# A change to a kernel

A Trainium2 kernel in Tile for eight cores. Each change is traced through the code before it is run; then its result is given, and at the end why.

## The inputs

From the reference program:

~~~python
D_MODEL = 1024
BATCH = 1
SEQ = 512
DEPTH = 1
HEAD_DIM = 64
N_Q_HEADS = D_MODEL // HEAD_DIM
N_KV_HEADS = N_Q_HEADS // 4
D_CONV = D_MODEL
CONV_WIDTH = 3
WINDOW = 128
BLOCK = 128
D_FF = ((8 * D_MODEL // 3 + 127) // 128) * 128
EPS = 1e-6
SPLITS = [D_CONV, D_CONV, D_CONV,
          N_Q_HEADS * HEAD_DIM, N_KV_HEADS * HEAD_DIM, N_KV_HEADS * HEAD_DIM,
          D_MODEL, D_MODEL]
D_IN = sum(SPLITS)
kernel_name = "hybrid_gated_conv_swa_encoder_block"
_drawn_inputs = setup_float32
def setup_float32(seed: int = 0) -> dict:
    key = jax.random.key(0)
    ks = jax.random.split(key, 16)
    nrm = jax.random.normal
    f32 = jnp.float32
    L, D = DEPTH, D_MODEL
    return {
        "x": nrm(ks[0], (BATCH, SEQ, D), f32),
        "c": nrm(ks[1], (BATCH, D), f32),
        "w_ada": nrm(ks[2], (L, D, 6 * D), f32) * (0.5 * D ** -0.5),
        "b_ada": nrm(ks[3], (L, 6 * D), f32) * 0.01,
        "norm1_gain": 1.0 + 0.02 * nrm(ks[4], (L, D), f32),
        "w_in": nrm(ks[5], (L, D, D_IN), f32) * D ** -0.5,
        "conv_w": nrm(ks[6], (L, CONV_WIDTH, D_CONV), f32) * CONV_WIDTH ** -0.5,
        "q_gain": 1.0 + 0.02 * nrm(ks[7], (L, HEAD_DIM), f32),
        "k_gain": 1.0 + 0.02 * nrm(ks[8], (L, HEAD_DIM), f32),
        "sink": 0.5 * nrm(ks[9], (L, N_Q_HEADS), f32),
        "w_o": nrm(ks[10], (L, D, D), f32) * D ** -0.5,
        "norm2_gain": 1.0 + 0.02 * nrm(ks[11], (L, D), f32),
        "w_up": nrm(ks[12], (L, D, 2 * D_FF), f32) * D ** -0.5,
        "ffn_conv_w": nrm(ks[13], (L, CONV_WIDTH, D_FF), f32) * CONV_WIDTH ** -0.5,
        "ffn_conv_b": 0.01 * nrm(ks[14], (L, D_FF), f32),
        "w_down": nrm(ks[15], (L, D_FF, D), f32) * D_FF ** -0.5,
    }
def setup_float32(seed=0):
    import zlib
    import numpy as np
    out = dict(_drawn_inputs(seed))
    spreads = {}
    factors = {'b_ada': 4.606,
     'norm1_gain': 7.692,
     'q_gain': 200.0,
     'k_gain': 200.0,
     'sink': 8.0,
     'norm2_gain': 64.0,
     'ffn_conv_b': 200.0}
    for name, (base, spread) in spreads.items():
        noise = np.random.default_rng([zlib.crc32(name.encode()), seed]).standard_normal(out[name].shape)
        drawn = base * np.exp(spread * noise) if base else spread * noise
        out[name] = __import__('jax').numpy.asarray(drawn.astype(out[name].dtype))
    for name, factor in factors.items():
        out[name] = (out[name] * factor).astype(out[name].dtype)
    return out
def setup_inputs():
    return {k: jnp.asarray(v).astype(jnp.bfloat16) for k, v in setup_float32(0).items()}
~~~

## The kernel

This version passes the check below.

~~~python
import numpy as np
import ml_dtypes
from concourse import mybir
import concourse.bass as bass
ALL = ("core_a", "core_b", "hbm")
def input_shard_spec():
    return {
        "conv_w": (None, None, ALL),
        "sink": (None, ALL),
        "ffn_conv_w": (None, None, ALL),
        "ffn_conv_b": (None, ALL),
    }
def kernel(tc, ins, outs):
    nc = tc.nc
    bf = mybir.dt.bfloat16
    f32 = mybir.dt.float32
    A = mybir.AluOpType
    F = mybir.ActivationFunctionType
    EPS = 1e-6
    G8 = [list(range(8))]
    x, w_ada, w_in = ins["x"][0], ins["w_ada"][0], ins["w_in"][0]
    w_o, w_up, w_down = ins["w_o"][0], ins["w_up"][0], ins["w_down"][0]
    out = outs[0][0]
    q = np.arange(128)[:, None]
    j = np.arange(384)[None, :]
    dist = np.abs(q + 128 - j)
    nd = np.where(dist <= 128, -dist.astype(np.float32), np.float32(-1e32))
    sel = np.zeros((128, 128), np.float32)
    sel[0:64, 0:64] = sel[0:64, 64:128] = np.eye(64)
    cst_d = nc.inline_tensor(np.concatenate([np.eye(128, dtype=np.float32), sel, nd], 1).astype(ml_dtypes.bfloat16), name="cst")
    slopes = (2.0 ** (-8.0 * np.arange(1, 17) / 16)).astype(np.float32).reshape(8, 2)
    sl_d = nc.inline_tensor(slopes, name="slopes")
    def after(inst, dep):
        tc.add_manual_dep(inst.ins, dep.ins.name,
                          mybir.DependencyInfo(mybir.DependencyClass.Sync, mybir.DependencyReason.DATA),
                          reason="keep the DMA queues free for the exchange")
    with tc.sbuf_pool(name="sb", bufs=1) as P, tc.psum_pool(name="ps", bufs=1) as PS, \
            tc.sbuf_pool(name="wk", bufs=2) as W:
        def bank(tag, shape=(128, 512), dt=f32):
            return PS.tile(list(shape), dt, name=tag, tag=tag, bufs={"mm": 3, "sc": 2, "pT": 1, "oT": 1, "sm": 1}[tag])
        mod1 = P.tile([128, 8, 2], f32, name="mod1")
        mod2 = P.tile([128, 8, 4], f32, name="mod2")
        zr = P.tile([128, 8, 64], bf, name="zr")
        hp = [P.tile([128, 2, 8, 64], bf, name=f"hp{i}") for i in range(4)]
        r2a = P.tile([128, 8, 64], f32, name="r2a")
        actr = [P.tile([128, 8, 64], bf, name=f"actr{i}") for i in range(3)]
        fing = [P.tile([128, 8, 256], bf, name=f"fing{i}") for i in range(2)]
        bufs = [mod1, mod2, zr, r2a] + hp + actr + fing
        with tc.collective(replica_groups=G8, sems=13, shared_outs=[b[:] for b in bufs]) as cc, \
                tc.manual_schedule():
            sem = iter(cc.sems)
            def send(dst, src, how, pattern):
                s = next(sem)
                inc = cc.remote_dma_broadcast_einops(dst[:], src, remote_sem=s, **{how: pattern})
                trig = cc.last_trigger
                cc.wait_inc(s, inc, acquire=[dst[:]])
                return trig
            ld = nc.sync.dma_start
            gd = nc.gpsimd.dma_start
            xt = [P.tile([128, 1024], bf, name=f"xt{t}", tag=f"xtam{t}") for t in range(4)]
            prA = P.tile([8, 128], bf, name="prA")
            prN = P.tile([16, 128], bf, name="prN")
            prQ = P.tile([8, 128], bf, name="prQ")
            prB = P.tile([32, 128], bf, name="prB")
            cst = P.tile([128, 640], bf, name="cst_sb")
            ident, sel2, negd = cst[:, 0:128], cst[0:64, 128:256], cst[:, 256:640]
            wada1 = P.tile([128, 8, 256], bf, name="wada1")
            nc.scalar.dma_start(out=prA[0:8, :], in_=ins["c"][0].rearrange("(k p) -> k p", p=128))
            ld(out=xt[0][:], in_=x[0:128, :])
            nc.scalar.dma_start(out=cst[:, 0:256], in_=cst_d[:, 0:256])
            pid = nc.sync.partition_id()
            ld(out=prN[8:10, :], in_=ins["b_ada"][0, bass.ds(pid * 256, 256)].rearrange("(k p) -> k p", p=128))
            ld(out=wada1[:], in_=w_ada[:, bass.ds(pid * 256, 256)].rearrange("(k p) c -> p k c", p=128))
            nc.scalar.dma_start(out=prN[0:8, :], in_=ins["norm1_gain"][0].rearrange("(k p) -> k p", p=128))
            for t in range(1, 4):
                ld(out=xt[t][:], in_=x[t * 128:(t + 1) * 128, :])
            pidg = nc.gpsimd.partition_id()
            for i, nm in enumerate(("q_gain", "k_gain")):
                gd(out=prQ[i:i + 1, :].rearrange("p (h c) -> p h c", h=2), in_=ins[nm][0:1, :].unsqueeze(1).to_broadcast([1, 2, 64]))
            gd(out=prQ[2:5, :], in_=ins["conv_w"][0])
            SEC = {"q": 3072, "cc": 1024, "cu": 2048, "cb": 0, "ga": 4608, "gb": 5632}
            win = {}
            def load_win(nm):
                win[nm] = P.tile([128, 8, 128], bf, name="w_" + nm)
                return ld(out=win[nm][:], in_=w_in[:, bass.ds(pid * 128 + SEC[nm], 128)].rearrange("(k p) c -> p k c", p=128))
            load_win("q")
            ld(out=cst[:, 256:640], in_=cst_d[:, 256:640])
            nc.vector.memset(prB[:], 0.0)
            eps = P.tile([128, 1], f32, name="eps")
            nc.vector.memset(eps[:], EPS)
            ones = P.tile([128, 512], bf, name="ones")
            nc.vector.memset(ones[:], 1.0)
            oblk = P.tile([128, 128], bf, name="oblk")
            nc.vector.memset(oblk[:], 0.0)
            nc.vector.memset(oblk[0:64, 0:64], 1.0)
            nc.vector.memset(oblk[64:128, 64:128], 1.0)
            nc.scalar.preload_act_table_set("natural_log_exp_and_others")
            wps = bank("sm")
            for _ in range(7):
                nc.tensor.matmul(wps[:], lhsT=ones[:, 0:128], rhs=ones[:], start=True, stop=True)
            xT = P.tile([128, 8, 512], bf, name="xT")
            ss = P.tile([128, 8], f32, name="ss")
            rs = P.tile([128, 4], f32, name="rs")
            def squares(t):
                sq = W.tile([128, 1024], bf, name="sq")
                nc.scalar.activation(sq[:, 0:512], xt[t][:, 0:512], F.Square, accum_out=ss[:, 2 * t:2 * t + 1])
                nc.vector.tensor_tensor_reduce(sq[:, 512:1024], xt[t][:, 512:1024], xt[t][:, 512:1024], 1.0, 0.0, A.mult, A.add, ss[:, 2 * t + 1:2 * t + 2])
                nc.vector.tensor_tensor(ss[:, 2 * t:2 * t + 1], ss[:, 2 * t:2 * t + 1], ss[:, 2 * t + 1:2 * t + 2], op=A.add)
                nc.scalar.activation(rs[:, t:t + 1], ss[:, 2 * t:2 * t + 1], F.Ln, scale=1.0 / 1024, bias=eps[:])
                nc.scalar.activation(rs[:, t:t + 1], rs[:, t:t + 1], F.Exp, scale=-0.5)
            def norm(t):
                xn = W.tile([128, 1024], bf, name="xn")
                nc.vector.tensor_scalar(xn[:], xt[t][:], rs[:, t:t + 1], None, op0=A.mult)
                tp = bank("mm", (128, 8, 128), bf)
                for k in range(8):
                    nc.tensor.transpose(tp[:, k, :], xn[:, k * 128:(k + 1) * 128], ident)
                return tp
            def evac(t, tp):
                nc.vector.tensor_copy(xT[:, 0:4, t * 128:(t + 1) * 128], tp[:, 0:4, :])
                nc.scalar.copy(xT[:, 4:8, t * 128:(t + 1) * 128], tp[:, 4:8, :])
            def warm(k):
                for _ in range(k):
                    nc.tensor.matmul(wps[:], lhsT=ones[:, 0:128], rhs=ones[:], start=True, stop=True)
            prAT = P.tile([128, 18], f32, name="prAT")
            cact = P.tile([128, 8], bf, name="cact")
            pps = bank("sc", (128, 32), bf)
            nc.tensor.transpose(pps[:, 0:8], prA[:], cst[0:8, 0:8])
            pn = bank("sc", (128, 32), bf)
            nc.tensor.transpose(pn[:, 0:10], prN[0:10, :], cst[0:10, 0:10])
            squares(0)
            nc.vector.tensor_copy(prAT[:, 0:8], pps[:, 0:8])
            ce = P.tile([128, 8], f32, name="ce")
            nc.scalar.activation(ce[:], prAT[:, 0:8], F.Exp, scale=-1.0)
            nc.vector.tensor_copy(prAT[:, 8:18], pn[:, 0:10])
            nc.vector.tensor_scalar(ce[:], ce[:], 1.0, None, op0=A.add)
            nc.vector.reciprocal(ce[:], ce[:])
            nc.vector.tensor_tensor(cact[:], ce[:], prAT[:, 0:8], op=A.mult)
            tp0 = norm(0)
            evac(0, tp0)
            def matvec(wt, n, bada, name):
                ps = bank("sc")
                for jj in range(n):
                    for k in range(8):
                        nc.tensor.matmul(ps[:, jj:jj + 1], lhsT=wt[:, k, jj * 128:(jj + 1) * 128], rhs=cact[:, k:k + 1],
                                         start=(k == 0), stop=(k == 7))
                ms = P.tile([128, n], f32, name=name)
                return ms, nc.vector.tensor_tensor(ms[:], ps[:, 0:n], bada, op=A.add)
            ms1, ms1_op = matvec(wada1, 2, prAT[:, 16:18], "ms1")
            t_mod1 = send(mod1, ms1[:], "repeat", "R p f -> S p R f")
            squares(1)
            tp1 = norm(1)
            squares(2)
            evac(1, tp1)
            warm(3)
            tp2 = norm(2)
            squares(3)
            evac(2, tp2)
            warm(3)
            evac(3, norm(3))
            sinkb = P.tile([128, 2], bf, name="sinkb")
            slp = P.tile([128, 2], f32, name="slp")
            gd(out=slp[:], in_=sl_d[bass.ds(pidg, 1), :].to_broadcast([128, 2]))
            gd(out=sinkb[:], in_=ins["sink"][0:1, :].to_broadcast([128, 2]))
            gd(out=prB[0:8, :], in_=ins["norm2_gain"][0].rearrange("(k p) -> k p", p=128))
            gd(out=prB[8:12, :], in_=ins["b_ada"][0, bass.ds(pidg * 512 + 2048, 512)].rearrange("(k p) -> k p", p=128))
            for jj in range(3):
                n = 128 if jj < 2 else 96
                gd(out=prB[12 + 3 * jj:15 + 3 * jj, 0:n], in_=ins["ffn_conv_w"][0, :, 128 * jj:128 * jj + n])
            gd(out=prB[21:23, :], in_=ins["ffn_conv_b"][0, 0:256].rearrange("(k p) -> k p", p=128))
            gd(out=prB[23:24, 0:96], in_=ins["ffn_conv_b"][0:1, 256:352])
            kvo = (pid // 2) * 64
            wkv = P.tile([128, 8, 2, 64], bf, name="w_kv")
            for r in range(2):
                d = ld(out=wkv[:, :, r, :], in_=w_in[:, bass.ds(kvo + 4096 + 256 * r, 64)].rearrange("(k p) c -> p k c", p=128))
                after(d, ms1_op)
            for nm in ("gb", "cc", "cu", "ga", "cb"):
                load_win(nm)
            wada2 = P.tile([128, 8, 512], bf, name="wada2")
            ld(out=wada2[:], in_=w_ada[:, bass.ds(pid * 512 + 2048, 512)].rearrange("(k p) c -> p k c", p=128))
            xo = P.tile([64, 1024], bf, name="xo")
            ld(out=xo[:], in_=x[bass.ds(pid * 64, 64), :])
            wo = P.tile([128, 8, 1024], bf, name="wo")
            for i in range(4):
                ld(out=wo[:, 2 * i:2 * i + 2, :], in_=w_o[i * 256:(i + 1) * 256, :].rearrange("(k p) c -> p k c", p=128))
            wua = P.tile([128, 8, 352], bf, name="wua")
            wug = P.tile([128, 8, 352], bf, name="wug")
            for wt, o in ((wua, 0), (wug, 2816)):
                for i in range(2):
                    ld(out=wt[:, 4 * i:4 * i + 4, :], in_=w_up[i * 512:(i + 1) * 512, bass.ds(pid * 352 + o, 352)].rearrange("(k p) c -> p k c", p=128))
            wd = [P.tile([128, 8, 1024], bf, name=f"wd{i}") for i in range(3)]
            wdv = w_down.rearrange("(r f) c -> f r c", r=8)
            chunks = []
            def load_wd(i, gate_op):
                jj, r = i // 8, i % 8
                n = 128 if jj < 2 else 96
                d = ld(out=wd[jj][:n, r, :], in_=wdv[jj * 128:jj * 128 + n, r, :])
                if gate_op is not None:
                    after(d, gate_op)
                chunks.append(d)
            for i in range(8):
                load_wd(i, chunks[-3] if i > 2 else None)
            m1 = mod1[:].rearrange("p r j -> p (r j)")
            a1 = P.tile([128, 8], f32, name="a1")
            nc.vector.scalar_tensor_tensor(a1[:], m1[:, 8:16], 1.0, prAT[:, 8:16], op0=A.add, op1=A.mult)
            hT = xT
            for k in range(8):
                if k in (2, 5, 7):
                    nc.scalar.activation(hT[:, k, :], xT[:, k, :], F.Identity, scale=a1[:, k:k + 1], bias=m1[:, k:k + 1])
                else:
                    nc.vector.tensor_scalar(hT[:, k, :], xT[:, k, :], a1[:, k:k + 1], m1[:, k:k + 1], op0=A.mult, op1=A.add)
            def proj_mm(ps, lhs, ks=range(8)):
                for k in ks:
                    nc.tensor.matmul(ps[:], lhsT=lhs(k), rhs=hT[:, k, :], start=(k == 0), stop=(k == 7))
            def wl(nm):
                return lambda k: win[nm][:, k, :]
            ppq = bank("pT", (128, 32), bf)
            nc.tensor.transpose(ppq[:, 0:5], prQ[0:5, :], cst[0:5, 0:5])
            prQT = P.tile([128, 5], f32, name="prQT")
            nc.vector.tensor_copy(prQT[:], ppq[:, 0:5])
            cwf = prQT[:, 2:5]
            qkg = P.tile([128, 1], f32, name="qkg")
            nc.vector.scalar_tensor_tensor(qkg[:], prQT[:, 0:1], 0.125, prQT[:, 1:2], op0=A.mult, op1=A.mult)
            nsink = P.tile([128, 2], f32, name="nsink")
            nc.vector.tensor_scalar(nsink[:], sinkb[:], -1.0, None, op0=A.mult)
            bias = P.tile([128, 2, 384], f32, name="bias")
            for h in range(2):
                nc.vector.tensor_scalar(bias[:, h, :], negd, slp[:, h:h + 1], None, op0=A.mult)
            sbs = {}
            for n in range(3):
                w = 384 if n else 256
                sbs[n] = P.tile([128, 2, 385], f32, name=f"sbs{n}")
                nc.gpsimd.tensor_copy(sbs[n][:, :, w], nsink[:])
            sbs[3] = sbs[0]
            qps = bank("mm")
            proj_mm(qps, wl("q"))
            sqq = W.tile([128, 512], bf, name="sqt")
            nc.scalar.activation(sqq[:], qps[:], F.Square)
            kps = bank("mm")
            kvl = lambda k: wkv[:, k, :, :]
            proj_mm(kps, kvl, range(0, 4))
            qss = bank("sc")
            nc.tensor.matmul(qss[:], lhsT=oblk[:], rhs=sqq[:], start=True, stop=True)
            proj_mm(kps, kvl, range(4, 8))
            def rstd(pss):
                r = W.tile([128, 512], f32, name="rqk")
                nc.scalar.activation(r[:], pss[:], F.Ln, scale=1.0 / 64, bias=eps[:])
                nc.scalar.activation(r[:], r[:], F.Exp, scale=-0.5)
                return r
            rq = rstd(qss)
            qn = P.tile([128, 512], bf, name="qn")
            nc.vector.scalar_tensor_tensor(qn[:], qps[:], qkg[:], rq[:], op0=A.mult, op1=A.mult)
            sqk = W.tile([128, 512], bf, name="sqt")
            nc.scalar.activation(sqk[0:64, :], kps[0:64, :], F.Square)
            kvs = P.tile([128, 512], bf, name="kvs")
            nc.vector.tensor_copy(kvs[:], kps[:])
            gbp = bank("mm")
            proj_mm(gbp, wl("gb"), range(0, 4))
            kss = bank("sc")
            nc.tensor.matmul(kss[:], lhsT=ones[0:64, 0:128], rhs=sqk[0:64, :], start=True, stop=True)
            kd = bank("sc")
            nc.tensor.matmul(kd[:], lhsT=sel2, rhs=kvs[0:64, :], start=True, stop=True)
            vps = bank("pT", (128, 4, 64), bf)
            for t in range(4):
                nc.tensor.transpose(vps[:, t, :], kvs[64:128, t * 128:(t + 1) * 128], cst[64:128, 64:128])
            proj_mm(gbp, wl("gb"), range(4, 8))
            rk = rstd(kss)
            nc.scalar.preload_act_table(F.Tanh)
            vt = P.tile([128, 4, 64], bf, name="vt")
            nc.vector.tensor_copy(vt[:], vps[:])
            kn = P.tile([128, 512], bf, name="kn")
            nc.vector.tensor_tensor(kn[:], kd[:], rk[:], op=A.mult)
            st = {}
            def scores(n):
                k0, k1 = max(0, n - 1), min(3, n + 1)
                nk = k1 - k0 + 1
                w = nk * 128
                off = (k0 - (n - 1)) * 128
                m = W.tile([128, 2], f32, name="m")
                den = W.tile([128, 2], f32, name="den")
                p = W.tile([128, 2, 386], bf, name="p")
                for h in range(2):
                    sc = bank("sc")
                    nc.tensor.matmul(sc[:, 0:w], lhsT=qn[64 * h:64 * h + 64, n * 128:(n + 1) * 128],
                                     rhs=kn[64 * h:64 * h + 64, k0 * 128:k0 * 128 + w], start=True, stop=True)
                    nc.vector.tensor_tensor_reduce(sbs[n][:, h, 0:w], sc[:, 0:w], bias[:, h, off:off + w], -1.0,
                                                   nsink[:, h:h + 1], A.add, A.min, m[:, h:h + 1])
                for h in range(2):
                    nc.scalar.activation(p[:, h, 0:w + 1], sbs[n][:, h, 0:w + 1], F.Exp, scale=-1.0, bias=m[:, h:h + 1], accum_out=den[:, h:h + 1])
                st[n] = (k0, nk, p, den)
            def pscale(n):
                k0, nk, p, den = st[n]
                nc.vector.reciprocal(den[:], den[:])
                for h in range(2):
                    nc.vector.tensor_scalar(p[:, h, 0:nk * 128], p[:, h, 0:nk * 128], den[:, h:h + 1], None, op0=A.mult)
            def ptrans(n):
                k0, nk, p, den = st[n]
                pT = bank("pT", (128, 2, 3, 128), bf)
                pTs = W.tile([128, 2, 3, 128], bf, name="pTs")
                for h in range(2):
                    for kb in range(nk):
                        nc.tensor.transpose(pT[:, h, kb, :], p[:, h, kb * 128:(kb + 1) * 128], ident)
                nc.scalar.copy(pTs[:, :, 0:nk, :], pT[:, :, 0:nk, :])
                st[n] = (k0, nk, pTs)
            z = P.tile([128, 512], bf, name="z")
            z1 = P.tile([128, 512], f32, name="z1")
            z2 = P.tile([128, 512], f32, name="z2")
            tb = P.tile([128, 512], f32, name="tb")
            def pv(n):
                k0, nk, pTs = st[n]
                oT = bank("oT", (128, 128))
                for h in range(2):
                    for kb in range(nk):
                        nc.tensor.matmul(oT[64 * h:64 * h + 64, :], lhsT=vt[:, k0 + kb, :],
                                         rhs=pTs[:, h, kb, :], start=(kb == 0), stop=(kb == nk - 1))
                st[n] = oT
            def gate(n):
                sl = slice(n * 128, (n + 1) * 128)
                nc.vector.scalar_tensor_tensor(z2[:, sl], tb[:, sl], 1.0, st[n][:], op0=A.add, op1=A.mult)
            nc.scalar.activation(tb[:], gbp[:], F.Tanh, scale=0.5)
            ccp = bank("mm")
            proj_mm(ccp, wl("cc"), range(0, 4))
            scores(0)
            proj_mm(ccp, wl("cc"), range(4, 8))
            ccs = P.tile([128, 512], f32, name="ccs")
            nc.scalar.copy(ccs[:], ccp[:])
            cup = bank("mm")
            proj_mm(cup, wl("cu"), range(0, 3))
            scores(1)
            pscale(0)
            proj_mm(cup, wl("cu"), range(3, 5))
            ptrans(0)
            proj_mm(cup, wl("cu"), range(5, 8))
            u = P.tile([128, 512], f32, name="u")
            nc.vector.tensor_tensor(u[:], cup[:], ccs[:], op=A.mult)
            cv = P.tile([128, 512], f32, name="cv")
            nc.scalar.activation(cv[:], u[:], F.Copy, scale=cwf[:, 1:2])
            pv(0)
            pscale(1)
            gap = bank("mm")
            proj_mm(gap, wl("ga"), range(0, 3))
            scores(2)
            ptrans(1)
            gate(0)
            proj_mm(gap, wl("ga"), range(3, 8))
            ta = P.tile([128, 512], f32, name="ta")
            nc.scalar.activation(ta[:], gap[:], F.Tanh, scale=0.5)
            nc.vector.scalar_tensor_tensor(cv[:, 1:512], u[:, 0:511], cwf[:, 0:1], cv[:, 1:512], op0=A.mult, op1=A.add)
            ppb = bank("sm", (128, 32), bf)
            nc.tensor.transpose(ppb[:, 0:24], prB[0:24, :], cst[0:24, 0:24])
            cbp = bank("mm")
            pv(1)
            gate(1)
            pscale(2)
            scores(3)
            proj_mm(cbp, wl("cb"), range(0, 4))
            ptrans(2)
            nc.vector.scalar_tensor_tensor(cv[:, 0:511], u[:, 1:512], cwf[:, 2:3], cv[:, 0:511], op0=A.mult, op1=A.add)
            proj_mm(cbp, wl("cb"), range(4, 8))
            pv(2)
            gate(2)
            wv_ = P.tile([128, 512], f32, name="wv_", tag="ccs")
            nc.vector.scalar_tensor_tensor(wv_[:], ta[:], 1.0, cv[:], op0=A.add, op1=A.mult)
            pscale(3)
            ptrans(3)
            nc.vector.tensor_tensor(z1[:], cbp[:], wv_[:], op=A.mult)
            prBT = P.tile([128, 24], f32, name="prBT")
            nc.scalar.copy(prBT[:], ppb[:, 0:24])
            g2n = prBT[:, 0:8]
            fcw = lambda n, tap, jj: prBT[0:n, 12 + 3 * jj + tap:13 + 3 * jj + tap]
            fcb = lambda n, jj: prBT[0:n, 21 + jj:22 + jj]
            ms2, _ = matvec(wada2, 4, prBT[:, 8:12], "ms2")
            t_m2 = send(mod2, ms2[:], "repeat", "R p f -> S p R f")
            pv(3)
            nc.vector.tensor_tensor(z[:, 0:384], z1[:, 0:384], z2[:, 0:384], op=A.add)
            gate(3)
            nc.vector.tensor_tensor(z[:, 384:512], z1[:, 384:512], z2[:, 384:512], op=A.add)
            t_z = send(zr, z[:].rearrange("p (s t) -> p s t", s=8), "rearrange", "R p S t -> S p R t")
            xop = bank("mm", (128, 8, 64), bf)
            for k in range(8):
                nc.tensor.transpose(xop[:, k, :], xo[:, k * 128:(k + 1) * 128], cst[0:64, 0:64])
            nc.scalar.preload_act_table_set("natural_log_exp_and_others")
            m2 = mod2[:].rearrange("p r j -> p (r j)")
            xoT = P.tile([128, 8, 64], f32, name="xoT", tag="w_q")
            nc.scalar.copy(xoT[:], xop[:])
            g1h = P.tile([128, 8], f32, name="g1h")
            nc.vector.tensor_scalar(g1h[:], m2[:, 0:8], 0.5, None, op0=A.mult)
            a2 = P.tile([128, 8], f32, name="a2")
            nc.vector.scalar_tensor_tensor(a2[:], m2[:, 16:24], 1.0, g2n, op0=A.add, op1=A.mult)
            g1a = P.tile([128, 8], f32, name="g1a")
            nc.vector.tensor_tensor(g1a[:], g1h[:], a2[:], op=A.mult)
            xoa = P.tile([128, 8, 64], f32, name="xoa", tag="w_kv")
            nc.vector.tensor_tensor(xoa[:], xoT[:], a2[:].unsqueeze(2).to_broadcast([128, 8, 64]), op=A.mult)
            sh2 = P.tile([128, 8], bf, name="sh2")
            nc.vector.tensor_copy(sh2[:], m2[:, 8:16])
            for i in range(8, 12):
                load_wd(i, t_z)
            NB = [128, 128, 96]
            x1 = P.tile([128, 8, 64], f32, name="x1", tag="w_gb")
            sq1 = P.tile([128, 8, 64], bf, name="sq1")
            yg = [P.tile([128, 2, 64], f32, name=f"yg{i}") for i in range(4)]
            t_h = []
            for i in range(4):
                yp = bank("mm", (128, 2, 64))
                for b in range(2):
                    for r in range(8):
                        nc.tensor.matmul(yp[:, b, :], lhsT=wo[:, r, (2 * i + b) * 128:(2 * i + b + 1) * 128], rhs=zr[:, r, :],
                                         start=(r == 0), stop=(r == 7))
                hs = P.tile([128, 2, 64], bf, name=f"hs{i}")
                for b in range(2):
                    c = 2 * i + b
                    nc.vector.scalar_tensor_tensor(hs[:, b, :], yp[:, b, :], g1a[:, c:c + 1], xoa[:, c, :], op0=A.mult, op1=A.add)
                t_h.append(send(hp[i], hs[:], "repeat", "R p k t -> S p k R t"))
                for b in range(2):
                    c = 2 * i + b
                    nc.scalar.activation(yg[i][:, b, :], yp[:, b, :], F.Identity, scale=g1h[:, c:c + 1])
            for i in range(4):
                nc.vector.tensor_tensor(x1[:, 2 * i:2 * i + 2, :], yg[i][:], xoT[:, 2 * i:2 * i + 2, :], op=A.add)
                nc.scalar.activation(sq1[:, 2 * i:2 * i + 2, :], x1[:, 2 * i:2 * i + 2, :], F.Square)
            for i in range(12, 24):
                load_wd(i, t_h[3] if i < 15 else chunks[-3])
            shp = bank("sm")
            for gi, wt in ((0, wua), (1, wug)):
                for jj in range(3):
                    n = NB[jj]
                    for k in range(8):
                        nc.tensor.matmul(shp[0:n, gi * 3 + jj:gi * 3 + jj + 1], lhsT=wt[:, k, jj * 128:jj * 128 + n], rhs=sh2[:, k:k + 1],
                                         start=(k == 0), stop=(k == 7))
            shb = P.tile([128, 6], f32, name="shb")
            for c0, c1, n in ((0, 2, 128), (2, 3, 96), (3, 5, 128), (5, 6, 96)):
                nc.vector.tensor_copy(shb[0:n, c0:c1], shp[0:n, c0:c1])
            bt = P.tile([128, 3], f32, name="bt")
            am = [P.tile([128, 514], f32, name=f"am{jj}", tag=f"xtam{jj}") for jj in range(3)]
            for jj in range(3):
                n = NB[jj]
                nc.vector.tensor_tensor(bt[0:n, jj:jj + 1], fcw(n, 0, jj), fcw(n, 1, jj), op=A.add)
                nc.vector.tensor_tensor(bt[0:n, jj:jj + 1], bt[0:n, jj:jj + 1], fcw(n, 2, jj), op=A.add)
                nc.vector.tensor_tensor(bt[0:n, jj:jj + 1], bt[0:n, jj:jj + 1], shb[0:n, jj:jj + 1], op=A.mult)
                nc.vector.tensor_tensor(bt[0:n, jj:jj + 1], bt[0:n, jj:jj + 1], fcb(n, jj), op=A.add)
                nc.vector.tensor_scalar(am[jj][0:n, 0:1], shb[0:n, jj:jj + 1], -1.0, None, op0=A.mult)
                nc.vector.tensor_scalar(am[jj][0:n, 513:514], shb[0:n, jj:jj + 1], -1.0, None, op0=A.mult)
            def up_mm(ps, wt, jj, ks):
                n = NB[jj]
                for k in ks:
                    nc.tensor.matmul(ps[0:n, :], lhsT=wt[:, k, jj * 128:jj * 128 + n], rhs=hp[k // 2][:, k % 2, :, :],
                                     start=(k == 0), stop=(k == 7))
            r2f = r2a[:].rearrange("p r t -> p (r t)")
            gl, at = {}, {}
            def a_mul(ps, jj):
                n = NB[jj]
                nc.vector.tensor_tensor(am[jj][0:n, 1:513], ps[0:n, :], r2f[0:n, :], op=A.mult)
            def a_post(jj):
                n = NB[jj]
                at = W.tile([128, 512], f32, name="at", tag="sq")
                nc.scalar.activation(at[0:n, :], am[jj][0:n, 1:513], F.Identity, scale=fcw(n, 1, jj), bias=bt[0:n, jj:jj + 1])
                t2 = W.tile([128, 512], f32, name="t2", tag="xn")
                nc.scalar.activation(t2[0:n, :], am[jj][0:n, 2:514], F.Copy, scale=fcw(n, 2, jj))
                nc.gpsimd.tensor_tensor(at[0:n, :], at[0:n, :], t2[0:n, :], op=A.add)
                nc.vector.scalar_tensor_tensor(at[0:n, :], am[jj][0:n, 0:512], fcw(n, 0, jj), at[0:n, :], op0=A.mult, op1=A.add)
                gl[jj] = P.tile([128, 512], f32, name=f"gl{jj}", tag=("u", "cv", "tb")[jj])
                nc.scalar.activation(gl[jj][0:n, :], at[0:n, :], F.Gelu_apprx_tanh)
            act = [P.tile([128, 512], bf, name=f"act{i}") for i in range(3)]
            nc.gpsimd.memset(act[2][96:128, :], 0.0)
            def g_post(ps, jj):
                n = NB[jj]
                gm = W.tile([128, 512], f32, name="gm", tag="rqk")
                nc.vector.tensor_tensor(gm[0:n, :], ps[0:n, :], r2f[0:n, :], op=A.mult)
                nc.vector.scalar_tensor_tensor(act[jj][0:n, :], gm[0:n, :], shb[0:n, 3 + jj:4 + jj], gl[jj][0:n, :], op0=A.add, op1=A.mult)
                return send(actr[jj], act[jj][:].rearrange("p (s t) -> p s t", s=8), "rearrange", "R p S t -> S p R t")
            ap = [bank("mm") for _ in range(3)]
            ssp = bank("oT")
            for i in range(4):
                for jj in range(3):
                    up_mm(ap[jj], wua, jj, (2 * i, 2 * i + 1))
                if i == 1:
                    for b in range(8):
                        nc.tensor.matmul(ssp[:, 0:64], lhsT=ones[:, 0:128], rhs=sq1[:, b, :], start=(b == 0), stop=(b == 7))
                    r2 = P.tile([128, 64], f32, name="r2")
                    nc.scalar.activation(r2[:], ssp[:, 0:64], F.Ln, scale=1.0 / 1024, bias=eps[:])
                    nc.scalar.activation(r2[:], r2[:], F.Exp, scale=-0.5)
                    send(r2a, r2[:], "repeat", "R p t -> S p R t")
                    nc.scalar.preload_act_table(F.Gelu_apprx_tanh)
            a_mul(ap[0], 0)
            a_mul(ap[1], 1)
            a_post(0)
            a_mul(ap[2], 2)
            a_post(1)
            g0, g1 = bank("sc"), bank("sc")
            up_mm(g0, wug, 0, range(8))
            g_post(g0, 0)
            a_post(2)
            up_mm(g1, wug, 1, range(8))
            g_post(g1, 1)
            g2p = bank("mm")
            up_mm(g2p, wug, 2, range(8))
            g_post(g2p, 2)
            def down(tag, hf, jj):
                ps = bank(tag, (128, 4, 64))
                n = NB[jj]
                for b in range(4):
                    c = 4 * hf + b
                    for r in range(8):
                        nc.tensor.matmul(ps[:, b, :], lhsT=wd[jj][0:n, r, c * 128:(c + 1) * 128], rhs=actr[jj][0:n, r, :],
                                         start=(r == 0), stop=(r == 7))
                return ps
            def down_add(ps, hf, dst, slot=(0, 1, 2, 3)):
                for b in range(4):
                    c = 4 * hf + b
                    nc.vector.scalar_tensor_tensor(dst[:, slot[b], :], ps[:, b, :], m2[:, 24 + c:25 + c], x1[:, c, :], op0=A.mult, op1=A.add)
            def finish(ps, hf):
                x2 = P.tile([128, 4, 64], bf, name=f"x2_{hf}")
                down_add(ps, hf, x2, (0, 2, 1, 3))
                fp = bank("pT", (128, 2, 128), bf)
                for i in range(2):
                    nc.tensor.transpose(fp[:, i, :], x2[:, 2 * i:2 * i + 2, :], ident)
                fin = P.tile([128, 256], bf, name=f"fin{hf}")
                nc.vector.tensor_copy(fin[:], fp[:].rearrange("p i c -> p (i c)"))
                send(fing[hf], fin[:], "repeat", "R p f -> S p R f")
                for b in range(2):
                    eng = nc.sync if b == 0 else nc.scalar
                    c0 = hf * 512 + b * 256
                    eng.dma_start(out=out[:, c0:c0 + 256].rearrange("(r t) c -> t r c", r=8), in_=fing[hf][b * 64:(b + 1) * 64, :, :])
            for jj in range(2):
                d0, d1 = down("mm", 0, jj), down("mm", 1, jj)
                down_add(d0, 0, x1[:, 0:4, :])
                down_add(d1, 1, x1[:, 4:8, :])
            e0 = down("oT", 0, 2)
            e1 = down("sm", 1, 2)
            finish(e0, 0)
            finish(e1, 1)
~~~

## The check

Each version is built for the chip and then run in the instruction-level simulator with its race detector on. The run must end, and the outputs must be finite and agree with the reference within bounds. A version can fail by a data race, a semaphore race, a deadlock, NaN or inf, wrong values, a read of memory that it has not written, or a refusal by the build. The simulator fills memory that was never written with NaN and refuses most reads of bytes that still belong to an earlier tile. Tile gives a tile its slot at its first write; tiles of one tag take their slots in the order in which the code first writes them, while other ready work may be reordered; a deadlock over slots is found when the kernel is built.

## Change 1, to the kernel above

~~~diff
--- before.py
+++ after.py
@@ -102,10 +102,14 @@
             ss = P.tile([128, 8], f32, name="ss")
             rs = P.tile([128, 4], f32, name="rs")
             def squares(t):
+                ssq(t)
+                rstd1(t)
+            def ssq(t):
                 sq = W.tile([128, 1024], bf, name="sq")
                 nc.scalar.activation(sq[:, 0:512], xt[t][:, 0:512], F.Square, accum_out=ss[:, 2 * t:2 * t + 1])
                 nc.vector.tensor_tensor_reduce(sq[:, 512:1024], xt[t][:, 512:1024], xt[t][:, 512:1024], 1.0, 0.0, A.mult, A.add, ss[:, 2 * t + 1:2 * t + 2])
                 nc.vector.tensor_tensor(ss[:, 2 * t:2 * t + 1], ss[:, 2 * t:2 * t + 1], ss[:, 2 * t + 1:2 * t + 2], op=A.add)
+            def rstd1(t):
                 nc.scalar.activation(rs[:, t:t + 1], ss[:, 2 * t:2 * t + 1], F.Ln, scale=1.0 / 1024, bias=eps[:])
                 nc.scalar.activation(rs[:, t:t + 1], rs[:, t:t + 1], F.Exp, scale=-0.5)
             def norm(t):
@@ -135,8 +139,6 @@
             nc.vector.tensor_scalar(ce[:], ce[:], 1.0, None, op0=A.add)
             nc.vector.reciprocal(ce[:], ce[:])
             nc.vector.tensor_tensor(cact[:], ce[:], prAT[:, 0:8], op=A.mult)
-            tp0 = norm(0)
-            evac(0, tp0)
             def matvec(wt, n, bada, name):
                 ps = bank("sc")
                 for jj in range(n):
@@ -145,18 +147,24 @@
                                          start=(k == 0), stop=(k == 7))
                 ms = P.tile([128, n], f32, name=name)
                 return ms, nc.vector.tensor_tensor(ms[:], ps[:, 0:n], bada, op=A.add)
+            tp0 = norm(0)
             ms1, ms1_op = matvec(wada1, 2, prAT[:, 16:18], "ms1")
             t_mod1 = send(mod1, ms1[:], "repeat", "R p f -> S p R f")
-            squares(1)
+            ssq(1)
+            evac(0, tp0)
+            rstd1(1)
+            ssq(2)
             tp1 = norm(1)
-            squares(2)
+            rstd1(2)
+            ssq(3)
             evac(1, tp1)
+            tp2 = norm(2)
             warm(3)
-            tp2 = norm(2)
-            squares(3)
+            rstd1(3)
             evac(2, tp2)
+            tp3 = norm(3)
+            evac(3, tp3)
             warm(3)
-            evac(3, norm(3))
             sinkb = P.tile([128, 2], bf, name="sinkb")
             slp = P.tile([128, 2], f32, name="slp")
             gd(out=slp[:], in_=sl_d[bass.ds(pidg, 1), :].to_broadcast([128, 2]))
@@ -197,14 +205,14 @@
                 if gate_op is not None:
                     after(d, gate_op)
                 chunks.append(d)
-            for i in range(8):
+            for i in range(6):
                 load_wd(i, chunks[-3] if i > 2 else None)
             m1 = mod1[:].rearrange("p r j -> p (r j)")
             a1 = P.tile([128, 8], f32, name="a1")
             nc.vector.scalar_tensor_tensor(a1[:], m1[:, 8:16], 1.0, prAT[:, 8:16], op0=A.add, op1=A.mult)
             hT = xT
             for k in range(8):
-                if k in (2, 5, 7):
+                if k in (2, 5):
                     nc.scalar.activation(hT[:, k, :], xT[:, k, :], F.Identity, scale=a1[:, k:k + 1], bias=m1[:, k:k + 1])
                 else:
                     nc.vector.tensor_scalar(hT[:, k, :], xT[:, k, :], a1[:, k:k + 1], m1[:, k:k + 1], op0=A.mult, op1=A.add)
@@ -318,67 +326,68 @@
                 nc.vector.scalar_tensor_tensor(z2[:, sl], tb[:, sl], 1.0, st[n][:], op0=A.add, op1=A.mult)
             nc.scalar.activation(tb[:], gbp[:], F.Tanh, scale=0.5)
             ccp = bank("mm")
-            proj_mm(ccp, wl("cc"), range(0, 4))
+            proj_mm(ccp, wl("cc"), range(0, 2))
             scores(0)
-            proj_mm(ccp, wl("cc"), range(4, 8))
+            proj_mm(ccp, wl("cc"), range(2, 6))
+            scores(1)
+            proj_mm(ccp, wl("cc"), range(6, 8))
+            pscale(0)
             ccs = P.tile([128, 512], f32, name="ccs")
             nc.scalar.copy(ccs[:], ccp[:])
             cup = bank("mm")
-            proj_mm(cup, wl("cu"), range(0, 3))
-            scores(1)
-            pscale(0)
-            proj_mm(cup, wl("cu"), range(3, 5))
+            proj_mm(cup, wl("cu"), range(0, 4))
+            scores(2)
             ptrans(0)
-            proj_mm(cup, wl("cu"), range(5, 8))
+            proj_mm(cup, wl("cu"), range(4, 8))
+            pscale(1)
+            pv(0)
+            gate(0)
+            ppb = bank("sm", (128, 32), bf)
+            nc.tensor.transpose(ppb[:, 0:24], prB[0:24, :], cst[0:24, 0:24])
+            prBT = P.tile([128, 24], f32, name="prBT")
+            nc.vector.tensor_copy(prBT[:], ppb[:, 0:24])
+            g2n = prBT[:, 0:8]
+            fcw = lambda n, tap, jj: prBT[0:n, 12 + 3 * jj + tap:13 + 3 * jj + tap]
+            fcb = lambda n, jj: prBT[0:n, 21 + jj:22 + jj]
+            gap = bank("mm")
+            proj_mm(gap, wl("ga"), range(0, 2))
+            scores(3)
+            ptrans(1)
             u = P.tile([128, 512], f32, name="u")
             nc.vector.tensor_tensor(u[:], cup[:], ccs[:], op=A.mult)
             cv = P.tile([128, 512], f32, name="cv")
             nc.scalar.activation(cv[:], u[:], F.Copy, scale=cwf[:, 1:2])
-            pv(0)
-            pscale(1)
-            gap = bank("mm")
-            proj_mm(gap, wl("ga"), range(0, 3))
-            scores(2)
-            ptrans(1)
-            gate(0)
-            proj_mm(gap, wl("ga"), range(3, 8))
+            pscale(2)
+            proj_mm(gap, wl("ga"), range(2, 6))
+            pv(1)
+            gate(1)
+            ptrans(2)
+            proj_mm(gap, wl("ga"), range(6, 8))
+            nc.vector.scalar_tensor_tensor(cv[:, 1:512], u[:, 0:511], cwf[:, 0:1], cv[:, 1:512], op0=A.mult, op1=A.add)
+            pscale(3)
+            cbp = bank("mm")
+            proj_mm(cbp, wl("cb"), range(0, 3))
+            ptrans(3)
             ta = P.tile([128, 512], f32, name="ta")
             nc.scalar.activation(ta[:], gap[:], F.Tanh, scale=0.5)
-            nc.vector.scalar_tensor_tensor(cv[:, 1:512], u[:, 0:511], cwf[:, 0:1], cv[:, 1:512], op0=A.mult, op1=A.add)
-            ppb = bank("sm", (128, 32), bf)
-            nc.tensor.transpose(ppb[:, 0:24], prB[0:24, :], cst[0:24, 0:24])
-            cbp = bank("mm")
-            pv(1)
-            gate(1)
-            pscale(2)
-            scores(3)
-            proj_mm(cbp, wl("cb"), range(0, 4))
-            ptrans(2)
-            nc.vector.scalar_tensor_tensor(cv[:, 0:511], u[:, 1:512], cwf[:, 2:3], cv[:, 0:511], op0=A.mult, op1=A.add)
-            proj_mm(cbp, wl("cb"), range(4, 8))
             pv(2)
             gate(2)
+            nc.vector.scalar_tensor_tensor(cv[:, 0:511], u[:, 1:512], cwf[:, 2:3], cv[:, 0:511], op0=A.mult, op1=A.add)
+            proj_mm(cbp, wl("cb"), range(3, 8))
+            pv(3)
             wv_ = P.tile([128, 512], f32, name="wv_", tag="ccs")
             nc.vector.scalar_tensor_tensor(wv_[:], ta[:], 1.0, cv[:], op0=A.add, op1=A.mult)
-            pscale(3)
-            ptrans(3)
+            gate(3)
             nc.vector.tensor_tensor(z1[:], cbp[:], wv_[:], op=A.mult)
-            prBT = P.tile([128, 24], f32, name="prBT")
-            nc.scalar.copy(prBT[:], ppb[:, 0:24])
-            g2n = prBT[:, 0:8]
-            fcw = lambda n, tap, jj: prBT[0:n, 12 + 3 * jj + tap:13 + 3 * jj + tap]
-            fcb = lambda n, jj: prBT[0:n, 21 + jj:22 + jj]
+            nc.vector.tensor_tensor(z[:], z1[:], z2[:], op=A.add)
             ms2, _ = matvec(wada2, 4, prBT[:, 8:12], "ms2")
+            t_z = send(zr, z[:].rearrange("p (s t) -> p s t", s=8), "rearrange", "R p S t -> S p R t")
             t_m2 = send(mod2, ms2[:], "repeat", "R p f -> S p R f")
-            pv(3)
-            nc.vector.tensor_tensor(z[:, 0:384], z1[:, 0:384], z2[:, 0:384], op=A.add)
-            gate(3)
-            nc.vector.tensor_tensor(z[:, 384:512], z1[:, 384:512], z2[:, 384:512], op=A.add)
-            t_z = send(zr, z[:].rearrange("p (s t) -> p s t", s=8), "rearrange", "R p S t -> S p R t")
             xop = bank("mm", (128, 8, 64), bf)
             for k in range(8):
                 nc.tensor.transpose(xop[:, k, :], xo[:, k * 128:(k + 1) * 128], cst[0:64, 0:64])
             nc.scalar.preload_act_table_set("natural_log_exp_and_others")
+            warm(5)
             m2 = mod2[:].rearrange("p r j -> p (r j)")
             xoT = P.tile([128, 8, 64], f32, name="xoT", tag="w_q")
             nc.scalar.copy(xoT[:], xop[:])
@@ -392,7 +401,7 @@
             nc.vector.tensor_tensor(xoa[:], xoT[:], a2[:].unsqueeze(2).to_broadcast([128, 8, 64]), op=A.mult)
             sh2 = P.tile([128, 8], bf, name="sh2")
             nc.vector.tensor_copy(sh2[:], m2[:, 8:16])
-            for i in range(8, 12):
+            for i in range(6, 8):
                 load_wd(i, t_z)
             NB = [128, 128, 96]
             x1 = P.tile([128, 8, 64], f32, name="x1", tag="w_gb")
@@ -416,8 +425,48 @@
             for i in range(4):
                 nc.vector.tensor_tensor(x1[:, 2 * i:2 * i + 2, :], yg[i][:], xoT[:, 2 * i:2 * i + 2, :], op=A.add)
                 nc.scalar.activation(sq1[:, 2 * i:2 * i + 2, :], x1[:, 2 * i:2 * i + 2, :], F.Square)
-            for i in range(12, 24):
-                load_wd(i, t_h[3] if i < 15 else chunks[-3])
+            for i in range(8, 24):
+                load_wd(i, t_h[3] if i < 11 else chunks[-3])
+            ssp = bank("oT")
+            warm(3)
+            for b in range(8):
+                nc.tensor.matmul(ssp[:, 0:64], lhsT=ones[:, 0:128], rhs=sq1[:, b, :], start=(b == 0), stop=(b == 7))
+            r2 = P.tile([128, 64], f32, name="r2")
+            nc.scalar.activation(r2[:], ssp[:, 0:64], F.Ln, scale=1.0 / 1024, bias=eps[:])
+            nc.scalar.activation(r2[:], r2[:], F.Exp, scale=-0.5)
+            send(r2a, r2[:], "repeat", "R p t -> S p R t")
+            nc.scalar.preload_act_table(F.Gelu_apprx_tanh)
+            def up_mm(ps, wt, jj, ks):
+                n = NB[jj]
+                for k in ks:
+                    nc.tensor.matmul(ps[0:n, :], lhsT=wt[:, k, jj * 128:jj * 128 + n], rhs=hp[k // 2][:, k % 2, :, :],
+                                     start=(k == 0), stop=(k == 7))
+            r2f = r2a[:].rearrange("p r t -> p (r t)")
+            gl, at = {}, {}
+            def a_mul(ps, jj):
+                n = NB[jj]
+                nc.vector.tensor_tensor(am[jj][0:n, 1:513], ps[0:n, :], r2f[0:n, :], op=A.mult)
+            ats, t2s = {}, {}
+            def a_tap(jj):
+                n = NB[jj]
+                ats[jj] = P.tile([128, 512], f32, name=f"at{jj}", tag=("z1", "z2", "ta")[jj])
+                t2s[jj] = P.tile([128, 512], f32, name=f"t2{jj}", tag=("w_cc", "w_cu", "w_ga")[jj])
+                nc.scalar.activation(ats[jj][0:n, :], am[jj][0:n, 1:513], F.Identity, scale=fcw(n, 1, jj), bias=bt[0:n, jj:jj + 1])
+                nc.scalar.activation(t2s[jj][0:n, :], am[jj][0:n, 2:514], F.Copy, scale=fcw(n, 2, jj))
+                nc.gpsimd.tensor_tensor(ats[jj][0:n, :], ats[jj][0:n, :], t2s[jj][0:n, :], op=A.add)
+            def a_gelu(jj):
+                n = NB[jj]
+                nc.vector.scalar_tensor_tensor(ats[jj][0:n, :], am[jj][0:n, 0:512], fcw(n, 0, jj), ats[jj][0:n, :], op0=A.mult, op1=A.add)
+                gl[jj] = P.tile([128, 512], f32, name=f"gl{jj}", tag=("u", "cv", "tb")[jj])
+                nc.scalar.activation(gl[jj][0:n, :], ats[jj][0:n, :], F.Gelu_apprx_tanh)
+            act = [P.tile([128, 512], bf, name=f"act{i}") for i in range(3)]
+            nc.gpsimd.memset(act[2][96:128, :], 0.0)
+            def g_post(ps, jj):
+                n = NB[jj]
+                gm = W.tile([128, 512], f32, name="gm", tag="rqk")
+                nc.vector.tensor_tensor(gm[0:n, :], ps[0:n, :], r2f[0:n, :], op=A.mult)
+                nc.vector.scalar_tensor_tensor(act[jj][0:n, :], gm[0:n, :], shb[0:n, 3 + jj:4 + jj], gl[jj][0:n, :], op0=A.add, op1=A.mult)
+                return send(actr[jj], act[jj][:].rearrange("p (s t) -> p s t", s=8), "rearrange", "R p S t -> S p R t")
             shp = bank("sm")
             for gi, wt in ((0, wua), (1, wug)):
                 for jj in range(3):
@@ -438,56 +487,20 @@
                 nc.vector.tensor_tensor(bt[0:n, jj:jj + 1], bt[0:n, jj:jj + 1], fcb(n, jj), op=A.add)
                 nc.vector.tensor_scalar(am[jj][0:n, 0:1], shb[0:n, jj:jj + 1], -1.0, None, op0=A.mult)
                 nc.vector.tensor_scalar(am[jj][0:n, 513:514], shb[0:n, jj:jj + 1], -1.0, None, op0=A.mult)
-            def up_mm(ps, wt, jj, ks):
-                n = NB[jj]
-                for k in ks:
-                    nc.tensor.matmul(ps[0:n, :], lhsT=wt[:, k, jj * 128:jj * 128 + n], rhs=hp[k // 2][:, k % 2, :, :],
-                                     start=(k == 0), stop=(k == 7))
-            r2f = r2a[:].rearrange("p r t -> p (r t)")
-            gl, at = {}, {}
-            def a_mul(ps, jj):
-                n = NB[jj]
-                nc.vector.tensor_tensor(am[jj][0:n, 1:513], ps[0:n, :], r2f[0:n, :], op=A.mult)
-            def a_post(jj):
-                n = NB[jj]
-                at = W.tile([128, 512], f32, name="at", tag="sq")
-                nc.scalar.activation(at[0:n, :], am[jj][0:n, 1:513], F.Identity, scale=fcw(n, 1, jj), bias=bt[0:n, jj:jj + 1])
-                t2 = W.tile([128, 512], f32, name="t2", tag="xn")
-                nc.scalar.activation(t2[0:n, :], am[jj][0:n, 2:514], F.Copy, scale=fcw(n, 2, jj))
-                nc.gpsimd.tensor_tensor(at[0:n, :], at[0:n, :], t2[0:n, :], op=A.add)
-                nc.vector.scalar_tensor_tensor(at[0:n, :], am[jj][0:n, 0:512], fcw(n, 0, jj), at[0:n, :], op0=A.mult, op1=A.add)
-                gl[jj] = P.tile([128, 512], f32, name=f"gl{jj}", tag=("u", "cv", "tb")[jj])
-                nc.scalar.activation(gl[jj][0:n, :], at[0:n, :], F.Gelu_apprx_tanh)
-            act = [P.tile([128, 512], bf, name=f"act{i}") for i in range(3)]
-            nc.gpsimd.memset(act[2][96:128, :], 0.0)
-            def g_post(ps, jj):
-                n = NB[jj]
-                gm = W.tile([128, 512], f32, name="gm", tag="rqk")
-                nc.vector.tensor_tensor(gm[0:n, :], ps[0:n, :], r2f[0:n, :], op=A.mult)
-                nc.vector.scalar_tensor_tensor(act[jj][0:n, :], gm[0:n, :], shb[0:n, 3 + jj:4 + jj], gl[jj][0:n, :], op0=A.add, op1=A.mult)
-                return send(actr[jj], act[jj][:].rearrange("p (s t) -> p s t", s=8), "rearrange", "R p S t -> S p R t")
+            warm(3)
             ap = [bank("mm") for _ in range(3)]
-            ssp = bank("oT")
             for i in range(4):
                 for jj in range(3):
                     up_mm(ap[jj], wua, jj, (2 * i, 2 * i + 1))
-                if i == 1:
-                    for b in range(8):
-                        nc.tensor.matmul(ssp[:, 0:64], lhsT=ones[:, 0:128], rhs=sq1[:, b, :], start=(b == 0), stop=(b == 7))
-                    r2 = P.tile([128, 64], f32, name="r2")
-                    nc.scalar.activation(r2[:], ssp[:, 0:64], F.Ln, scale=1.0 / 1024, bias=eps[:])
-                    nc.scalar.activation(r2[:], r2[:], F.Exp, scale=-0.5)
-                    send(r2a, r2[:], "repeat", "R p t -> S p R t")
-                    nc.scalar.preload_act_table(F.Gelu_apprx_tanh)
-            a_mul(ap[0], 0)
-            a_mul(ap[1], 1)
-            a_post(0)
-            a_mul(ap[2], 2)
-            a_post(1)
+            for jj in range(3):
+                a_mul(ap[jj], jj)
+            for jj in range(3):
+                a_tap(jj)
+            for jj in range(3):
+                a_gelu(jj)
             g0, g1 = bank("sc"), bank("sc")
             up_mm(g0, wug, 0, range(8))
             g_post(g0, 0)
-            a_post(2)
             up_mm(g1, wug, 1, range(8))
             g_post(g1, 1)
             g2p = bank("mm")
~~~

### Trace

1. Hunks in order.
 - `squares` is split into `ssq` and `rstd1` (tags `sq`, tiles `ss`, `rs`).
 - The x prologue is reordered (tag `mm` for `tp0..tp3`, `sc` for the matvec), with two `warm(3)` on `wps`.
 - The first `load_wd` loop covers 6 chunks instead of 8, and hT row 7 moves to Vector.
 - The attention/conv interleave is rewritten (W tags `p`, `m`, `den`, `pTs`; banks `sc`, `pT`, `oT`, `mm`, `sm`). `ppb`/`prBT` come earlier, z is one add, and z is sent before mod2. `warm(5)` is added after `xop`.
 - `load_wd` ranges become 6..8 and 8..24.
 - `ssp`, `r2` and the r2a send move before the up projection, with `warm(3)`.
 - `a_post` is split into `a_tap`/`a_gelu`, with tiles on tags z1, z2, ta, w_cc, w_cu, w_ga. Another `warm(3)` follows the `shp` work.

2. Prologue. `ssq(t)` fills columns 2t and 2t+1 of `ss` and adds them; `rstd1(t)` then reads column 2t and writes `rs[:, t]`. For t=0 `squares(0)` runs both. For t=1 the order is `ssq(1)`, `evac(0, tp0)`, `rstd1(1)`, `ssq(2)`, `norm(1)`; for t=3 `rstd1(3)` precedes `norm(3)`. Tag `sq` has two slots, and its tiles are only scratch outputs. Tag `mm` holds at most tp1 and tp2 before `evac(1, tp1)`. `cact` is written before the matvec. Each read has its writer above it.

3. wd chunks: 0..5, 6..7, 8..23 make 24 calls. `chunks[-3]` is first used at i=3 in the first loop and at i=11 in the last, when the list holds 3 and 11 entries. `i // 8` still gives jj 0, 1, 2. The whole of wd is loaded.

4. Slots of `p` (W, two). `scores(0)` takes one and `scores(1)` the other. `scores(2)` now stands before `ptrans(0)`, so the Exp of `scores(2)` on ScalarE needs the p of n=0 released, and that last access is the transposes of `ptrans(0)` on TensorE. Does this close a cycle? TensorE issues the two score matmuls, whose `sc` slots are freed by the Vector reduces, then the transposes; these need `pscale(0)` (earlier on Vector) and the `pT` bank (vps, freed by `vt`). None needs the Exp of n=2. The `nc.scalar.copy(pTs...)` of n=0 follows that Exp on ScalarE, but the transposes do not depend on it. No cycle per engine.

5. `scores(3)` before `ptrans(1)`: the Exp of n=3 needs the p of n=1 released by `ptrans(1)`. That needs `pscale(1)`, already placed on Vector, and `pT` freed by the ScalarE copy of n=0, which precedes the Exp of n=3. Open again only across engines, and no cycle. `sbs[3] = sbs[0]` is rewritten after the Exp of n=0; both widths are 256.

6. `oT` has one slot: pv(0), gate(0), pv(1), gate(1), pv(2), gate(2), pv(3), gate(3), then `ssp`, later `e0`. Each Vector read precedes the next first write. `mm`: ccp is copied to `ccs`, cup is consumed by u, gap by ta, cbp by z1, then xop. Three slots suffice.

7. `sm` has one slot (`"sm": 1`). Its tiles in code order are `wps`, `ppb`, `shp` and `e1`. In the passing code the last `warm` stands in the prologue, before `ppb = bank("sm", (128, 32), bf)`, so wps is finished before ppb's first write. Now `warm(5)` comes after `xop`, and two more `warm(3)` come after that. `warm` writes

 `nc.tensor.matmul(wps[:], lhsT=ones[:, 0:128], rhs=ones[:], start=True, stop=True)`

 with wps still the tile from the prologue; no line rebinds it. Its accessors therefore run to the `warm(3)` just before `ap = [bank("mm") ...]`.

8. Follow the slot. A tile's slot is free for the next of its tag only after all accessors of the first. `nc.tensor.transpose(ppb[:, 0:24], ...)` is ppb's first write, so it must wait for the release of wps, hence for all 5 + 3 + 3 later warm matmuls. Those are TensorE instructions placed after that transpose. TensorE keeps matmuls and transposes in order; the Trainium skill's TensorE page lets only weight loads be pulled ahead. So in code order the transpose waits for `warm(5)`, which sits behind it on the same queue.

9. Could the scheduler hoist the warm matmuls above ppb? They read only `ones` and write only wps, so they would be ready. But the region is under `tc.manual_schedule()`, and the act table preloads placed by hand rely on that order. How that call treats ready work is not in the printed lines. Hoisting of all eleven would be the only way out; a partial hoist still leaves wps live. The last `warm(3)` also follows `shp`, which needs the same slot after ppb, so the same knot is tied twice.

10. Is there another route, with ppb given a slot while wps lives? One slot exists, so no.

11. Remaining places. The 13 sends are mod1, z, mod2, four h, r2, three act and two fin, matching `sems=13`. `ats` take tags z1, z2, ta: 512 f32 on 2048 bytes, released by the z add and wv_. `t2s` take w_cc, w_cu, w_ga: 8×128 bf16 is also 2048 bytes, read last by the projections. `am` columns 0 and 513 are written before `a_tap`, and 1:513 by `a_mul`. `fcw`, `fcb` and `prBT` are defined before use. `ap` needs three `mm` slots, free after the yp tiles; `g2p` follows the a_mul reads. The GpSimd add touches SBUF only. hT row 7 on Vector has the same operands. No further fault.

12. Weighing: all moved reads close, and the crossing of `p` slots resolves between engines. The use of wps after ppb does not: ppb waits for wps's release, and wps's last writes stand behind ppb on TensorE. The forecast is a slot deadlock met when the kernel is built; the remaining doubt is whether the scheduler may hoist the warm matmuls.

Verdict before the run: it deadlocks (chance of passing: 22 in 100).

### Result

The version deadlocked.

~~~text
concourse.bass_interp.DeadlockException: Deadlock detected!
Tile sm_496 (needed by I-497, InstMatmult from kernel.py::346) is waiting for a slot of tag 'sm' (without tag= or offset=, a tile's tag is its name) of pool 'ps' (bufs=1); all of that tag's slots are held by sm_160.
If the tiles on a line above must be live at the same time, raise bufs= for their tag or give some of them another tag.
Core 0, ins I-499, InstTensorCopy from kernel.py::348 deadlocked waiting for instruction I-497, InstMatmult from kernel.py::346 to complete in instruction I-499
Core 0, ins I-501, InstMatmult from kernel.py::221 deadlocked waiting for instruction I-497, InstMatmult from kernel.py::346 to start in instruction I-501
Core 0, ins I-502, InstMatmult from kernel.py::221 deadlocked waiting for instruction I-501, InstMatmult from kernel.py::221 to start in instruction I-502
Core 0, ins I-507, InstMatmult from kernel.py::291 deadlocked waiting for instruction I-502, InstMatmult from kernel.py::221 to start in instruction I-507
Core 0, ins I-508, InstCustomDveAnt from kernel.py::293 deadlocked waiting for instruction I-507, InstMatmult from kernel.py::291 to complete in instruction I-508
Core 0, ins I-508, InstCustomDveAnt from kernel.py::293 deadlocked waiting for instruction I-499, InstTensorCopy from kernel.py::348 to start in instruction I-508
Core 0, ins I-510, InstMatmult from kernel.py::291 deadlocked waiting for instruction I-507, InstMatmult from kernel.py::291 to start in instruction I-510
Core 0, ins I-511, InstCustomDveAnt from kernel.py::293 deadlocked waiting for instruction I-510, InstMatmult from kernel.py::291 to complete in instruction I-511
Core 0, ins I-511, InstCustomDveAnt from kernel.py::293 deadlocked waiting for instruction I-508, InstCustomDveAnt from kernel.py::293 to start in instruction I-511
Core 0, ins I-511, InstCustomDveAnt from kernel.py::293 deadlocked waiting for instruction I-507, InstMatmult from 
~~~

## Trying a fix

Steps 7 and 8 already found this fault: `sm_496` is `ppb`, I-497 its transpose, and `sm_160` is `wps`, held for the eleven late warm matmuls. The repair can end `wps` before `ppb`; a fresh `sm` tile per `warm` call does so and keeps every `warm` of the change.

~~~diff
--- before.py
+++ after.py
@@ -124,6 +124,7 @@
                 nc.scalar.copy(xT[:, 4:8, t * 128:(t + 1) * 128], tp[:, 4:8, :])
             def warm(k):
+                wp = bank("sm")
                 for _ in range(k):
-                    nc.tensor.matmul(wps[:], lhsT=ones[:, 0:128], rhs=ones[:], start=True, stop=True)
+                    nc.tensor.matmul(wp[:], lhsT=ones[:, 0:128], rhs=ones[:], start=True, stop=True)
             prAT = P.tile([128, 18], f32, name="prAT")
             cact = P.tile([128, 8], bf, name="cact")
~~~

The `sm` tiles now follow one another: `wps`, two warms, `ppb`, two warms, `shp`, one warm, `e1`. `ppb` is read into `prBT` before `warm(5)`, and `shp` into `shb` before the last warm, so one slot suffices and no bank is added. The new waits point only to earlier Vector copies. The risk is a fault hidden behind the first, chiefly the `p` slots in `scores(3)` before `ptrans(1)`; steps 4 and 5 hold there, so it weighs little. Chance of passing: 88 in 100.

The patched version passed the check.

The run confirms that a fresh `sm` tile per `warm` call clears the slot deadlock and that the moved `p` reads pass the check; the patched version was not run on a chip. It cures the fault and keeps all of the change, but later warms wait for the `prBT` and `shb` copies. "The new waits point only to earlier Vector copies" is false: `ppb` and `shp` also wait for earlier warm matmuls on TensorE.

## Why change 1 failed

The deciding rule is that a slot is freed only after all accesses of its tile, wherever they stand in the code. The statement of the check says when a tile gets its slot, not when the slot is freed; the release rule comes from step 8 of the trace, and the message, which names the holder, fits it. Before the change, the place of the last `warm(3)` in the prologue protected these lines: nothing wrote `wps` after `ppb` had begun.

On a chip. The build stops while the instructions are being ordered, so no program exists and nothing reaches a chip.

The trace in hindsight. The forecast was right, and steps 7 and 8 decided it. One sentence of step 2 is false, without effect on the verdict: it lets tag `mm` hold tp1 and tp2 before `evac(1, tp1)`, but `tp2 = norm(2)` stands after that call. Step 9 left open whether the scheduler would hoist the warm matmuls under `tc.manual_schedule()`; the result shows that no hoist resolved the cycle. The `p` crossings that steps 4 and 5 found harmless also passed in the patched version.

To carry over. When a change adds calls to a helper that writes a tile captured from outside, remember that this tile keeps its slot until the last call. If another tile of the same tag, first written between the calls, needs that slot, the kernel deadlocks when a later call waits for that write, by data or by the order of its engine; with one slot, every other tile of the tag needs it.
